# A change to a kernel

A Trainium2 kernel in raw Bass. Each change is traced through the code before it is run; then its result is given, and at the end why.

## The inputs

From the reference program:

~~~python
D_MODEL = 1024
BATCH = 1
SEQ = 2048
DEPTH = 1
DEC_BATCH = 8
DEC_SEQ = 8
PAST_LEN = 16384
PAGE_SIZE = 128
D_MIX = D_MODEL
HEAD_DIM = 64
W_CONV = D_MIX // 4
W_GMLP = D_MIX // 2
W_POOL = D_MIX - W_CONV - W_GMLP
N_GMLP_HEADS = W_GMLP // HEAD_DIM
POOL_WINDOWS = (2, 4, 8, 16)
N_POOL_GROUPS = len(POOL_WINDOWS)
POOL_GROUP_DIM = W_POOL // N_POOL_GROUPS
CONV_WIDTH = 3
CONV_BUF = CONV_WIDTH - 1
POOL_BUF = max(POOL_WINDOWS) - 1
CHUNK = 128
D_FF = 4 * D_MODEL
D_IN_PROJ = 3 * W_CONV + 2 * W_GMLP + W_POOL
DEEPNORM_ALPHA = (2.0 * DEPTH) ** 0.25
DEEPNORM_BETA = (8.0 * DEPTH) ** -0.25
LN_EPS = 1e-5
kernel_name = "hymba_conv_gmlp_pool_deepnorm_adaln_step"
_drawn_inputs = setup_inputs
def setup_inputs(seed: int = 0) -> dict:
    key = jax.random.key(seed)
    ks = jax.random.split(key, 24)
    def nrm(k, shape, scale=1.0):
        return jax.random.normal(k, shape, jnp.float32) * scale
    return {
        "x_prompt": nrm(ks[0], (BATCH, SEQ, D_MODEL)),
        "x_sample": nrm(ks[1], (DEC_BATCH, DEC_SEQ, D_MODEL)),
        "c_prompt": nrm(ks[2], (BATCH, D_MODEL)),
        "c_sample": nrm(ks[3], (DEC_BATCH, D_MODEL)),
        "state_conv": nrm(ks[4], (DEPTH, DEC_BATCH, CONV_BUF, W_CONV)),
        "state_pool": nrm(ks[5], (DEPTH, DEC_BATCH, POOL_BUF, W_POOL)),
        "w_ada": nrm(ks[6], (DEPTH, D_MODEL, 6 * D_MODEL), 0.5 * D_MODEL ** -0.5),
        "b_ada": nrm(ks[7], (DEPTH, 6 * D_MODEL), 0.01),
        "w_in": nrm(ks[8], (DEPTH, D_MODEL, D_IN_PROJ), D_MODEL ** -0.5),
        "conv_w": nrm(ks[9], (DEPTH, CONV_WIDTH, W_CONV), CONV_WIDTH ** -0.5),
        "sgu_g": 1.0 + nrm(ks[10], (DEPTH, W_GMLP), 0.1),
        "sgu_b": nrm(ks[11], (DEPTH, W_GMLP), 0.01),
        "w_s": nrm(ks[12], (DEPTH, N_GMLP_HEADS, CHUNK, CHUNK), CHUNK ** -0.5),
        "b_s": 1.0 + nrm(ks[13], (DEPTH, N_GMLP_HEADS, CHUNK), 0.1),
        "pool_w": nrm(ks[14], (DEPTH, N_POOL_GROUPS, POOL_GROUP_DIM, POOL_GROUP_DIM), POOL_GROUP_DIM ** -0.5),
        "pool_scale": 1.0 + nrm(ks[15], (DEPTH, W_POOL), 0.1),
        "w_out": nrm(ks[16], (DEPTH, D_MIX, D_MODEL), DEEPNORM_BETA * D_MIX ** -0.5),
        "ln1_g": 1.0 + nrm(ks[17], (DEPTH, D_MODEL), 0.1),
        "ln1_b": nrm(ks[18], (DEPTH, D_MODEL), 0.01),
        "w_up": nrm(ks[19], (DEPTH, D_MODEL, D_FF), D_MODEL ** -0.5),
        "w_down": nrm(ks[20], (DEPTH, D_FF, D_MODEL), DEEPNORM_BETA * D_FF ** -0.5),
        "ln2_g": 1.0 + nrm(ks[21], (DEPTH, D_MODEL), 0.1),
        "ln2_b": nrm(ks[22], (DEPTH, D_MODEL), 0.01),
    }
def setup_inputs(seed=0):
    import zlib
    import numpy as np
    out = dict(_drawn_inputs(seed))
    spreads = {}
    factors = {'b_ada': 3.207,
     'sgu_b': 5.525,
     'b_s': 4.395,
     'pool_scale': 8.0,
     'ln1_b': 5.796,
     'ln2_b': 5.699}
    for name, (base, spread) in spreads.items():
        noise = np.random.default_rng([zlib.crc32(name.encode()), seed]).standard_normal(out[name].shape)
        drawn = base * np.exp(spread * noise) if base else spread * noise
        out[name] = __import__('jax').numpy.asarray(drawn.astype(out[name].dtype))
    for name, factor in factors.items():
        out[name] = (out[name] * factor).astype(out[name].dtype)
    return out
~~~

## The kernel

This version passes the check below. Parts that the changes do not touch are left out, as marked.

~~~python
from contextlib import ExitStack
import concourse.bass as bass
from concourse import mybir
F32 = mybir.dt.float32
F32R = mybir.dt.float32r
I32 = mybir.dt.int32
ACT = mybir.ActivationFunctionType
ALU = mybir.AluOpType
P = 128
D = 1024
KD = D // P
SEQ = 2048
GT = 512
SUPERS = SEQ // GT
NB, DT = 8, 8
ST = NB * DT
W_CONV, W_GMLP, W_POOL = 256, 512, 256
FF = 4 * D
HEADS = 8
HALF = D // 2
COL_B, COL_C, COL_X = 0, W_CONV, 2 * W_CONV
COL_U = 3 * W_CONV
COL_V = COL_U + W_GMLP
# ... lines 24 to 29 left out
SH1, SC1, G1, SH2, SC2, G2 = range(6)
# ... lines 31 to 46 left out
def mlp_order():
    out = [("U", 0, i) for i in range(4)]
    for b in range(1, ALL_BLOCKS):
# ... lines 50 to 52 left out
        elif b == LAST:
# ... lines 54 to 91 left out
N_ADA = 24
ADA_COLS = 6 * D // N_ADA
ADA_FIRST = 2 * D // ADA_COLS
def ada_col(u):
# ... lines 96 to 101 stand in the diff
    return 80 + 64 * s
N_PRE = 3 + 2 + 2 + 1 + 1 + 2 + 1
def bcast(ap, n):
    return ap.partition_broadcast(n)
# ... lines 106 to 142 left out
def ada_pieces_after(f):
    return [ADA_FIRST + 2 * f, ADA_FIRST + 2 * f + 1] if f < 4 else [ADA_FIRST + 4 + f]
def mixer_stages(s, vector):
# ... lines 146 to 152 left out
    elif vector or first:
# ... lines 154 to 157 left out
    if first:
        out, u = [], ADA_FIRST
# ... lines 160 to 169 left out
def decoder_layer_kernel(nc, x_prompt, x_sample, c_prompt, c_sample, state_conv, state_pool,
                         w_ada, b_ada, w_in, conv_w, sgu_g, sgu_b, w_s, b_s, pool_w, pool_scale,
                         w_out, ln1_g, ln1_b, w_up, w_down, ln2_g, ln2_b,
                         y_prompt, y_sample, o_conv_p, o_pool_p, o_conv_s, o_pool_s, o_v_s,
                         mod_rows, x_norm, w_mix):
    ctx = ExitStack()
    with ctx:
        ctx.enter_context(nc.allow_non_contiguous_dma(reason="small tables turned by the DMA, once"))
        def sb(name, shape, dt=F32):
            return ctx.enter_context(nc.sbuf_tensor(name, shape, dt))
        def sem(name):
            return ctx.enter_context(nc.semaphore(name))
        ARENA = 18432 + 20480
        arena0 = (nc.sbuf_base + 31) // 32 * 32
        sb("arena", [P, ARENA // 4])
        used = {"mixer": 0, "mlp": 0}
        def at(phase, name, shape, dt=F32):
            n = 4
            for k in shape[1:]:
                n *= k
            off = used[phase]
            used[phase] += n
            assert used[phase] <= ARENA and n % 32 == 0
            return nc.alloc_sbuf_tensor_at(name, shape, dt, offset=arena0 + off)
        spl = at("mixer", "spl", [P, 2, 2, GT + ST], F32R)
        wsT = at("mixer", "wsT", [P, 2, HEADS, P], F32R)
        wsS = at("mixer", "wsS", [P, 2, HEADS, ST], F32R)
        pwT = at("mixer", "pwT", [P, 2, 2, P], F32R)
# ... lines 198 to 203 stand in the diff
        rows = at("mlp", "rows", [P, 3, D])
        G2_ROW, LN_G, LN_B = range(3)
        W = sb("w_hilo", [P, SLOTS, 2, D], F32R)
        raw = sb("w_raw", [P, RAW, D])
        hA = sb("hA", [P, 2, KD, GT + ST], F32R)
        mix0 = (nc.sbuf_base + 31) // 32 * 32
        sb("mix_place", [P, 2 * KD * (GT + ST)])
# ... lines 211 to 213 left out
        xt = sb("xt", [P, 5, D])
        acc = sb("acc", [P, 5, D])
        ident = sb("ident", [P, P])
        modT = sb("modT", [P, 6 * KD, 1 + NB])
        scale2 = sb("scale2", [P, KD, 1 + NB])
        bias2 = sb("bias2", [P, KD, 1 + NB])
        gs = sb("gs", [P, D])
        htmp = sb("htmp", [P, 2, GT + ST])
        convw = sb("convw", [P, 2, 3])
        pscale = sb("pscale", [P, 2])
        sgu_gT = sb("sgu_gT", [P, 4])
        invw = sb("invw", [P, 2])
        invtab = sb("invtab", [P, 2, 16])
        zcarry = sb("zcarry", [P, 2, CONV_BUF])
        pcarry = sb("pcarry", [P, 2, POOL_BUF])
        zstate = sb("zstate", [P, 2, NB * CONV_BUF])
# ... lines 230 to 236 stand in the diff
        flat = acc[:, :, :].rearrange("p t d -> p (t d)")
        off = [0]
        def scratch(n):
            off[0] += n
            assert off[0] <= 5 * D
# ... lines 242 to 253 left out
        prep, w_s_rows, c_rows = acc[:, 2:4, :], g1row, xs[:, 0, :]
        next_rows = [gs[:, :], xt[:, 4, :], rows[:, LN_G, :], rows[:, LN_B, :]]
        mix_buf = [xt[:, 4, :], gs[:, :]]
# ... lines 257 to 264 left out
        s_c = sem("s_c")
        s_pre = sem("s_pre")
        x0_loaded = sem("x0_loaded")
        ada_in = [sem(f"ada_in{i}") for i in range(4)]
        ada_mm = sem("ada_mm")
# ... lines 270 to 276 stand in the diff
        s_fence = sem("s_fence")
        s_cT = sem("s_cT")
        s_ident = sem("s_ident")
        xs_split = sem("xs_split")
        xs_tr = sem("xs_tr")
        s_silu = sem("s_silu")
# ... lines 283 to 290 left out
        s_chain = sem("s_chain")
# ... lines 292 to 371 left out
            return [(ps[:, bank, 0:n], 0), (ps[:, bank + 1, 0:GT - n], n),
                    (ps[:, bank + 1, GT - n:n], None)]
        def ada_buffer(u):
# ... lines 375 to 382 stand in the diff
            return x[:, part, a:b, :].rearrange("p k n -> p (k n)")
        def sample_hid(f, part):
            return hid_s[:, f // 4 % 2, f % 4, ST * part:ST * part + ST]
        def n_rows(s, t):
            return x_norm[s * GT + P * t:s * GT + P * t + rows_of(t), :]
        block = ctx.enter_context(nc.Block())
        @block.sync
# ... lines 390 to 418 stand in the diff
                         state_conv[0].rearrange("b r c -> (b r) c")).then_inc(s_pre, 16)
            sp.dma_start(htmp[0:NB * POOL_BUF, 1, 0:W_POOL],
                         state_pool[0].rearrange("b r c -> (b r) c")).then_inc(s_pre, 16)
            for half in range(2):
                sp.dma_start(gate_tab[64 * half:64 * half + 64, :, :],
                             bcast(b_s[0].rearrange("(q two) i -> two q i", two=2)[half], 64)
# ... lines 425 to 430 left out
            sp.dma_start(lnT[:, 0, :], ln1_g[0].rearrange("(k p) -> p k", p=P)).then_inc(s_pre, 16)
            sp.dma_start(lnT[:, 1, :], ln1_b[0].rearrange("(k p) -> p k", p=P)).then_inc(s_pre, 16)
# ... lines 433 to 439 stand in the diff
            for g in range(4):
                q, c = 64 * (g % 2), g // 2
# ... lines 442 to 450 left out
            def slab(g, free=True):
# ... lines 452 to 454 left out
                if g < MLP0:
                    n = g % MIX_SLABS
                    if n < SLAB_FM:
                        src, k = w_in_v[:, 2 * n:2 * n + 2, COL_V:COL_V + W_GMLP], 2
                    elif n < SLAB_O:
                        col = FM_COLS[n - SLAB_FM]
                        src, k = w_in_v[:, :, col:col + P], KD
                    else:
                        h, pair = (n - SLAB_O) // 4, O_PAIRS[(n - SLAB_O) % 4]
                        src, k = w_out_v[:, pair[0]:pair[0] + 2, HALF * h:HALF * h + HALF], 2
                    dst = raw[:, slot, :].rearrange("p (k n) -> p k n", k=k)
                else:
                    kind, b, i = MLP_ORDER[g - MLP0]
                    k, B = b % BLOCKS, FACTOR_B[i] if kind == "K" else None
                    dst = raw[:, slot, :]
                    if kind == "U":
                        dst = dst.rearrange("p (k n) -> p k n", k=KD)
                        src = w_up_v[:, :, P * (4 * k + i):P * (4 * k + i) + P]
                    elif kind == "P":
                        src = w_down_v[:, 4 * k + i, :]
                    elif B >= T1:
                        src = w_mix[B - T1, k]
                    else:
                        dst = dst.rearrange("p (q n) -> p q n", q=2)
                        col = HALF if B == B22 else 0
                        src = w_pair_v[:, k, :, 0 if B == B11 else 1, col:col + HALF]
                sp.dma_start(dst, src).then_inc(raw_loaded[slot], 16)
# ... lines 482 to 486 left out
            def weight_mix(g):
                for c, (after, buf) in enumerate(MIX_JOBS):
                    turn = [x for _, x in MIX_JOBS[0:c]].count(buf)
                    b, q, cols = mix_view(c)
                    if g == after + 2:
                        sp.wait_ge(mix_made, c + 1)
                        sp.dma_start(w_mix[:, b, :, HALF * q + cols.start:HALF * q + cols.stop].rearrange(
                                         "k p n -> p k n"),
                                     mix_buf[buf].rearrange("p (k n) -> p k n", k=4)).then_inc(mix_stored[buf], 16)
                for c, (after, buf) in enumerate(MIX_JOBS):
                    turn = [x for _, x in MIX_JOBS[0:c]].count(buf)
                    b, q, cols = mix_view(c)
                    if g == after:
                        if turn:
                            sp.wait_ge(mix_stored[buf], 16 * turn)
                        elif buf == 0:
                            sp.wait_ge(xs_tr, 1)
                        else:
                            sp.wait_ge(ada_tr, N_ADA)
                        for i in range(2):
                            sp.dma_start(mix_buf[buf][:, HALF * i:HALF * i + HALF].rearrange("p (d n) -> p d n", d=2),
                                         w_pair_v[:, b, q, i, :].rearrange("p (d n) -> p d n", d=2)[:, :, cols]
                                         ).then_inc(mix_in[buf], 16)
            def stage(e, t):
                if t >= 2 or e > 1:
                    sp.wait_ge(xt_tr, 4 * (e - 1) + t - 1)
                if e < SUPERS:
                    src = x_prompt[0, e * GT + P * t:e * GT + P * t + P, :]
                else:
                    src = n_rows(0, t)
                sp.dma_start(xs[:, t % 2, :], src).then_inc(stage_in[t % 2], 16)
# ... lines 518 to 521 left out
            def load_gs(which):
                for b in range(NB):
                    sp.dma_start(gs[DT * b:DT * b + DT, :],
                                 bcast(mod_rows[1 + b, which * D:which * D + D], DT)).then_inc(gs_loaded, 16)
# ... lines 526 to 532 left out
            def store_y(s, t):
                if s < SUPERS - 1:
                    sp.wait_ge(y_ready, 4 * s + t + 1)
                elif t >= 2:
# ... lines 537 to 539 left out
                if t < 4:
                    dst = y_prompt[0, s * GT + P * t:s * GT + P * t + P, :]
                else:
# ... lines 543 to 552 stand in the diff
                    ada_piece(n + 3)
                slab(n, free=n >= RAW)
            sp.wait_ge(x_split, 8)
            sp.dma_start(g1row[:, 0:W_GMLP], bcast(sgu_b[0], P)).then_inc(bias_in, 16)
            for f in range(N_FM):
# ... lines 558 to 562 left out
                    ada_piece(u[1])
                if f == 6:
                    stage(1, 0)
# ... lines 566 to 577 stand in the diff
            slab(23)
            for s in range(1, SUPERS):
                for n in range(MIX_SLABS):
# ... lines 581 to 586 left out
                    if n == 7 and s == SUPERS - 1:
# ... lines 588 to 590 left out
                        for i, row in enumerate((sgu_g, sgu_b)):
                            sp.dma_start(xs[0:ST, 1, W_GMLP * i:W_GMLP * i + W_GMLP], bcast(row[0], ST)
                                         ).then_inc(sgu_rows, 16)
                    if n == 15 and s == SUPERS - 1:
                        sp.wait_ge(v_rows, 1)
                        sp.dma_start(o_v_s[0].rearrange("b t c -> (b t) c"), gs[0:ST, 0:W_GMLP]
                                     ).then_inc(v_stored, 16)
                        sp.wait_ge(v_stored, 16)
                        load_gs(G1)
# ... lines 600 to 608 left out
            def next_n(s, t):
                if t >= 2:
                    sp.wait_ge(x1_ready, 4 * s + 4)
                elif s:
                    sp.wait_ge(n_tr, KD * s)
                elif t == 0:
# ... lines 615 to 624 left out
            def load_ln(g, b):
                sp.dma_start(rows[:, LN_G, :], bcast(g[0], P)).then_inc(rows_loaded, 16)
                sp.dma_start(rows[:, LN_B, :], bcast(b[0], P)).then_inc(rows_loaded, 16)
            for n, (kind, b, i) in enumerate(MLP_ORDER):
# ... lines 629 to 632 left out
                if s == 0:
                    if (r, i) == (1, 2):
                        store_n(SUPERS - 1)
                    if (r, i) == (2, 1):
                        sp.wait_ge(n_stored, 64 * SUPERS + 16)
                        sp.dma_start(rows[:, G2_ROW, :], bcast(mod_rows[0, G2 * D:G2 * D + D], P)
                                     ).then_inc(rows_loaded, 16)
                        load_ln(ln1_g, ln1_b)
                    if (r, i) == (2, 3):
                        sp.wait_ge(st_rows, 8)
                        for dst, k, q in STATES:
                            sp.dma_start(dst, gs[0:k, 2 * P * q:2 * P * q + 2 * P]).then_inc(st_stored, 16)
# ... lines 645 to 661 left out
                else:
                    if (r, i) == (1, 1):
                        load_gs(G2)
# ... lines 665 to 674 left out
        def _(pool):
            count = [0]
            def step(ins):
# ... lines 678 to 683 stand in the diff
            for m in (ln_now, ln_end):
                step(pool.memset(m[0][:, :, :], 1.0))
            pool.memset(prep[:, :, :], 0.0).then_inc(s_prep, 1)
            step(pool.memset(zcarry[:, :, :], 0.0))
            step(pool.memset(pcarry[:, :, :], 0.0))
            for g, w in enumerate(WINDOWS):
                q, c = 64 * (g % 2), g // 2
                step(pool.memset(invw[q:q + 64, c:c + 1], 1.0 / w))
                step(pool.memset(invtab[q:q + 64, c, :], 1.0 / w))
                for t in range(w - 1):
                    step(pool.memset(invtab[q:q + 64, c, t:t + 1], 1.0 / (t + 1)))
# ... lines 695 to 705 left out
            step(pool.affine_select(out=v, in_=v, compare_op=ALU.is_ge, fill=0.0,
                                    base=0, pattern=[[0, HEADS], [1, ST]], channel_multiplier=-1))
            step(pool.tensor_copy(wsS[0:ST, 0, :, :], v))
            step(pool.tensor_tensor(wsS[0:ST, 1, :, :], v, wsS[0:ST, 0, :, :], ALU.subtract))
            v = prep[:, 0, 0:2 * P].rearrange("p (c n) -> p c n", c=2)
            step(pool.tensor_copy(pwT[:, 0, :, :], v))
            step(pool.tensor_tensor(pwT[:, 1, :, :], v, pwT[:, 0, :, :], ALU.subtract))
            v = prep[:, 1, :].rearrange("p (h i) -> p h i", h=HEADS)
            step(pool.affine_select(out=v, in_=v, compare_op=ALU.is_ge, fill=0.0,
                                    base=0, pattern=[[0, HEADS], [1, P]], channel_multiplier=-1))
            step(pool.tensor_copy(wsT[:, 0, :, :], v))
# ... lines 717 to 724 left out
            def weight_mix(c, buf):
                pool.wait_ge(mix_in[buf], 32 * ([x for _, x in MIX_JOBS[0:c]].count(buf) + 1))
                b11, b12, b21, b22 = (mix_buf[buf][:, Q * k:Q * k + Q] for k in range(4))
                step(pool.tensor_tensor(b11, b12, b11, ALU.subtract))
                step(pool.tensor_tensor(b12, b22, b12, ALU.subtract))
                step(pool.tensor_tensor(b22, b22, b11, ALU.subtract))
                pool.tensor_tensor(b21, b21, b22, ALU.subtract).then_inc(mix_made, 1)
            def end_rows(t, n):
# ... lines 733 to 738 left out
                pool.tensor_tensor(x, x, rows[0:rows_of(t), LN_B, :], ALU.add).then_inc(y_pool, 1)
# ... lines 740 to 745 left out
            for g in range(2, N_SLABS):
                lo_part(g)
                for c, (after, buf) in enumerate(MIX_JOBS):
                    if g == after - 1:
                        weight_mix(c, buf)
# ... lines 751 to 753 left out
                    gate_acc(s, t)
            for n, t in enumerate((3, 2, 4)):
                end_rows(t, n + 1)
# ... lines 757 to 763 stand in the diff
                act.wait_ge(raw_loaded[g % RAW], (g // RAW + 1) * 16)
                if free:
                    act.wait_ge(slab_used, g - SLOTS + 1)
                act.activation(W[:, g % SLOTS, 0, :], raw[:, g % RAW, :], ACT.Copy).then_inc(hi_done, 1)
            def x0_affine(k):
                act.wait_ge(x0_tr, k + 1)
                act.wait_ge(ada_T, 2 * (k // 2) + 2)
                if k >= 2:
                    act.wait_ge(x_split, k - 1)
                act.activation(htmp[:, k % 2, 0:GT], ps[:, 2 * (k % 2), :], ACT.Identity,
                               bias=modT[:, SH1 * KD + k, 0:1], scale=modT[:, SC1 * KD + k, 0:1]
                               ).then_inc(x_tmp, 1)
            def x_affine(e, t):
# ... lines 777 to 779 left out
                for half in range(2):
                    for q in range(4):
                        k = 4 * half + q
                        tile = ps[:, set_banks(e, t)[half], P * q:P * q + P]
                        if e < SUPERS:
                            shift, scale = modT[:, SH1 * KD + k, 0:1], modT[:, SC1 * KD + k, 0:1]
# ... lines 786 to 798 left out
            def relu2(b, i, nt):
# ... lines 800 to 802 left out
                elif b == LAST and i:
                    act.wait_ge(hid_ready, 3 * pair - 1)
                elif pair:
# ... lines 806 to 877 left out
            for kind, b, i in MLP_ORDER:
                s = b // BLOCKS
                if kind == "U":
# ... lines 881 to 883 left out
                    elif b == LAST:
# ... lines 885 to 900 left out
        def _(pe):
            def mm3(out, w_hi, w_lo, x_hi, x_lo, start, stop):
                pe.matmul(out, w_hi, x_hi, start=start, stop=False)
# ... lines 904 to 932 stand in the diff
            for c in range(2):
                pe.transpose(ps[:, 5, 16 * c:16 * c + 16], htmp[0:16, 0, P * c:P * c + P], ident[0:16, 0:16])
            for c in range(2):
                pe.transpose(ps[:, 5, 128 + 120 * c:128 + 120 * c + 120],
                             htmp[0:120, 1, P * c:P * c + P], ident[0:120, 0:120])
            for h in range(HEADS):
                ins = pe.transpose(ps[:, 6 + h // 4, P * (h % 4):P * (h % 4) + P],
                                   w_s_rows[:, P * h:P * h + P], ident[:, :])
# ... lines 941 to 958 left out
                        ins.then_inc(v_done, 1)
                ins.then_inc(slab_used, 1)
# ... lines 961 to 966 stand in the diff
                ins.then_inc(x0_tr, 1)
            def ada_next(u):
# ... lines 969 to 980 left out
            ada_turn(ADA_FIRST - 1)
# ... lines 982 to 984 left out
            pe.wait_ge(ada_T, ADA_FIRST)
            for k in range(KD):
                ins = pe.transpose(ps[:, 1 + 2 * (k // 4), P * (k % 4):P * (k % 4) + ST],
                                   xt[0:ST, 4, P * k:P * k + P], ident[0:ST, 0:ST])
# ... lines 989 to 1006 left out
            def x_transposes(e, t):
                src = xs[:, t % 2, :]
                pe.wait_ge(stage_in[t % 2], 16 * (2 * (e - 1) + t // 2 + 1))
                if e < SUPERS and t < 2:
                    pe.wait_ge(fm_evac, N_FM * (e - 1) + (12 if t or e == 1 else 10))
                    if e == 1 and t == 0:
                        pe.wait_ge(ada_T, N_ADA)
                elif e == SUPERS and t == 0:
                    pe.wait_ge(fm_evac, N_FM * SUPERS)
                elif t:
                    pe.wait_ge(x_split, 8 * e + 2 * (t - 2 if e < SUPERS else t - 1) + 2)
                for k in range(KD):
                    ins = pe.transpose(ps[:, set_banks(e, t)[k // 4], P * (k % 4):P * (k % 4) + P],
                                       src[:, P * k:P * k + P], ident[:, :])
                ins.then_inc(xt_tr, 1)
            def mixer(s):
# ... lines 1023 to 1027 left out
                for stage in mixer_stages(s, False):
                    if stage[0] == "F":
# ... lines 1030 to 1033 left out
                        elif s:
# ... lines 1035 to 1038 left out
                    elif stage[0] == "B":
# ... lines 1040 to 1048 left out
                    elif stage[0] == "S":
# ... lines 1050 to 1199 left out
            def n_transposes(s, k):
# ... lines 1201 to 1203 left out
                elif s == 0:
                    pe.wait_ge(h2s_split, 1)
                for t in range(4):
                    ins = pe.transpose(ps[:, 2 + k % 2, P * t:P * t + P], next_rows[t][:, P * k:P * k + P],
                                       ident[:, :])
                ins.then_inc(n_tr, 1)
            def sample_transposes():
                pe.wait_ge(xn_dve, 2 * SUPERS + 1)
                pe.wait_ge(st_rows, 8)
                for k in range(KD):
                    ins = pe.transpose(ps[:, 2, ST * k:ST * k + ST], xt[0:ST, 4, P * k:P * k + P],
                                       ident[0:ST, 0:ST])
                ins.then_inc(h2s_tr, 1)
            def state_transposes():
                for c in range(2):
                    for q, a in enumerate((zlast[:, c, 0:CONV_BUF], zlast[:, c, CONV_BUF:],
                                           plast[:, c, 0:POOL_BUF], plast[:, c, POOL_BUF:])):
                        ins = pe.transpose(ps[0:a.shape[1], 2 + c, P * q:P * q + P], a, ident[:, :])
                ins.then_inc(st_tr, 1)
            for kind, b, i in MLP_ORDER:
                if kind == "U":
                    up(b, i)
                elif kind == "K":
# ... lines 1227 to 1236 left out
        def _(dve):
            local = [0]
            def step(ins):
                ins.then_inc(s_chain, 1)
                local[0] += 1
            def sync():
                dve.wait_ge(s_chain, local[0])
            def do(ins):
                step(ins)
                sync()
# ... lines 1247 to 1270 stand in the diff
            def rsqrt(a, b, ln):
                mv, rstd, rtmp = ln
                var, y, u = mv[:, a:b, 1], rstd[:, a:b], rtmp[:, a:b]
                do(dve.tensor_scalar(var, var, EPS, None, ALU.add))
                do(dve.tensor_scalar(y.bitcast(I32), var.bitcast(I32), 1, None, ALU.logical_shift_right))
                do(dve.tensor_scalar(y.bitcast(I32), y.bitcast(I32), -1.0, RSQRT_MAGIC, ALU.mult, ALU.add))
                for _ in range(3):
                    do(dve.tensor_tensor(u, y, y, ALU.mult))
                    do(dve.scalar_tensor_tensor(u, u, -0.5, var, ALU.mult, ALU.mult))
                    do(dve.scalar_tensor_tensor(y, u, 1.5, y, ALU.add, ALU.mult))
            def sums(t, i, x):
                step(dve.bn_stats(st[0:rows_of(t), t, i, :], x))
            def mean_var(t, n, ln):
# ... lines 1284 to 1286 left out
                step(dve.bn_aggr(ln[0][0:r, t, :], st[0:r, t, 0:n, :].rearrange("p a b -> p (a b)")))
# ... lines 1288 to 1291 left out
            def scale_bias(a, b, ln, sem_, value):
                sync()
                rsqrt(a, b, ln)
                signal(dve.scalar_tensor_tensor(ln[2][:, a:b], ln[0][:, a:b, 0], -1.0, ln[1][:, a:b],
# ... lines 1296 to 1299 left out
            def modulate_sample(o, src, mul, add):
                do(dve.tensor_tensor(o, src, mul, ALU.mult))
                do(dve.tensor_tensor(o, o, add, ALU.add))
            def x0_sample():
                dve.wait_ge(xs_tr, 1)
                x = acc[:, 0, 0:KD * ST].rearrange("p (k b t) -> p k b t", k=KD, b=NB)
                for half in range(2):
                    ks = slice(4 * half, 4 * half + 4)
                    src = ps[:, 1 + 2 * half, :].rearrange("p (k n) -> p k n", k=4)[:, :, 0:ST]
                    mul, add = (modT[:, q * KD + 4 * half:q * KD + 4 * half + 4, 1:].unsqueeze(3)
                                .to_broadcast([P, 4, NB, DT]) for q in (SC1, SH1))
                    modulate_sample(x[:, ks], src.rearrange("p k (b t) -> p k b t", b=NB), mul, add)
                x = acc[:, 0, 0:KD * ST].rearrange("p (k n) -> p k n", k=KD)
                signal(split(hA[:, 0, :, GT:GT + ST], hA[:, 1, :, GT:GT + ST], x), xs_split, 1)
            def h2_sample():
                dve.wait_ge(h2s_tr, 1)
                for half in range(2):
                    x = ps[:, 2, 256 * half:256 * half + 256].rearrange("p (k b t) -> p k b t", k=4, b=NB)
                    mul, add = (m[:, 4 * half:4 * half + 4, 1:].unsqueeze(3).to_broadcast([P, 4, NB, DT])
                                for m in (scale2, bias2))
                    modulate_sample(x, x, mul, add)
                x = ps[:, 2, :].rearrange("p (k n) -> p k n", k=KD)
                signal(split(hA[:, 0, :, GT:GT + ST], hA[:, 1, :, GT:GT + ST], x), h2s_split, 1)
            def n_feature(s, k):
                n = KD * (SUPERS + s + 1) + k + 1
                dve.wait_ge(n_high, KD * s + k + 1)
                signal(dve.tensor_tensor(hA[:, 1, k, 0:GT], ps[:, 2 + k % 2, :], hA[:, 0, k, 0:GT], ALU.subtract),
                       x_split, n)
            def x0_feature(k):
                dve.wait_ge(x_tmp, k + 1)
                signal(split(hA[:, 0, k, 0:GT], hA[:, 1, k, 0:GT], htmp[:, k % 2, 0:GT]), x_split, k + 1)
            def x_tile(e, t):
                for half in range(2):
# ... lines 1333 to 1336 left out
                    signal(split(hA[:, 0, ks, tokens(t)], hA[:, 1, ks, tokens(t)], x), x_split, n)
            def v_tile(s, t, pos):
# ... lines 1339 to 1341 left out
                if t == 4:
                    dve.wait_ge(sgu_rows, 32)
                    o = gs[0:r, 0:W_GMLP]
                    do(dve.tensor_tensor(o, v, xs[0:r, 1, 0:W_GMLP], ALU.mult))
                    signal(dve.tensor_tensor(o, o, xs[0:r, 1, W_GMLP:], ALU.add), v_rows, 1)
                signal(split(spl[0:r, pos % 2, 0, 0:W_GMLP], spl[0:r, pos % 2, 1, 0:W_GMLP], v),
                       v_norm, 4 * s + pos + 1)
            def sgu_half(s, t, half, count):
                dve.wait_ge(sgu_done, 8 * s + count)
                r = rows_of(t)
                for a in range(2):
                    pair = 2 * half + a
                    for odd in range(2):
                        q = slice(64 * odd, 64 * odd + 64)
                        src = ps[q, sgu_bank(t, half), (2 * a + odd) * r:(2 * a + odd) * r + r]
                        dst = sg[q, pair, tokens(t)]
                        table = gate_tab[q, pair, 0:r]
                        if t == 4:
                            src = src.rearrange("p (b i) -> p b i", b=NB)
                            dst = dst.rearrange("p (b i) -> p b i", b=NB)
# ... lines 1362 to 1371 left out
            def bias_table():
                for half in range(2):
                    dve.wait_ge(bias_done, half + 1)
                    for odd in range(2):
                        q = slice(64 * odd, 64 * odd + 64)
                        src = ps[q, 0, :].rearrange("p (a h i) -> p a h i", a=2, h=2)[:, :, odd, :]
# ... lines 1378 to 1383 left out
            def copy_pieces(s, f, nt, bank, prompt, sample, other=None):
                ps_ = pieces(bank, nt)
                for n, (src, a) in enumerate(ps_):
                    w = src.shape[1]
                    if a is not None:
                        dst = prompt[:, a:a + w]
                        o = None if other is None else other[:, a:a + w]
                    else:
                        src = src.rearrange("p (b i) -> p b i", b=NB)
                        dst = sample
# ... lines 1394 to 1437 left out
            def pool_fm(s, nt, f, bank):
# ... lines 1439 to 1452 left out
                for z, cut, n, d, shape in seqs:
                    L = POOL_BUF + n
                    A, B = shape(bufA), shape(bufB)
# ... lines 1456 to 1491 left out
            def out_tile(s, nt, h, t):
# ... lines 1493 to 1502 left out
                do(dve.tensor_tensor(o, o, g1row[:, cols] if t < 4 else gs[0:ST, cols], ALU.mult))
                x = xt[0:r, t, cols]
                signal(dve.scalar_tensor_tensor(x, x, ALPHA, o, ALU.mult, ALU.add), o_evac, 8 * s + nt * h + t + 1)
# ... lines 1506 to 1508 left out
            def mixer(s):
# ... lines 1510 to 1535 left out
                for stage in mixer_stages(s, True):
# ... lines 1537 to 1540 left out
                    elif stage[0] == "B":
                        bias_table()
                        some_v(1)
                    elif stage[0] == "S":
# ... lines 1545 to 1550 left out
                    elif stage[0] == "V":
                        some_v(stage[1])
                    elif stage[0] == "A":
                        ada_add(stage[1])
                        if stage[1] > ADA_FIRST:
                            ada_turned(stage[1] - 1)
                    elif stage[0] == "E":
# ... lines 1558 to 1572 left out
                for t in range(nt):
                    out_tile(s, nt, 1, t)
                scale_bias(0, nt, ln_end, o_stats, s + 1)
# ... lines 1576 to 1581 stand in the diff
            do(dve.tensor_copy(pstate[:, :, :], ps[:, 5, 128:368].rearrange("p (c n) -> p c n", c=2)))
            dve.wait_ge(s_prep, 1)
            dve.tensor_copy(prep[:, 1, :].rearrange("p (b n) -> p b n", b=2), ps[:, 6:8, :]).then_inc(s_pret, 1)
# ... lines 1585 to 1593 left out
            ada_turned(ADA_FIRST - 1)
            x0_feature(6)
            x0_feature(7)
            dve.wait_ge(ada_T, ADA_FIRST)
            x0_sample()
            dve.wait_ge(s_prep, 2)
            for s in range(SUPERS):
                mixer(s)
            def low(b, pair, a, k, x, count):
# ... lines 1603 to 1605 left out
                signal(dve.tensor_tensor(flat_part(h, 1, a, k), x, flat_part(h, 0, a, k), ALU.subtract),
# ... lines 1607 to 1616 left out
            def add_pair(b, pair):
# ... lines 1618 to 1620 left out
                do(dve.tensor_tensor(s1, a21, a22, ALU.add))
                step(dve.tensor_tensor(s3, a11, a21, ALU.subtract))
                do(dve.tensor_tensor(s2, s1, a11, ALU.subtract))
                signal(dve.tensor_tensor(s4, a12, s2, ALU.subtract), s_sums, 2 * b + pair + 1)
# ... lines 1625 to 1631 left out
            def first_x1(s, t):
# ... lines 1633 to 1635 left out
                signal(dve.tensor_tensor(x, x, rows[0:r, LN_B, :], ALU.add), x1_ready, 4 * s + t + 1)
            def end_residual(s, t):
# ... lines 1638 to 1640 left out
                do(dve.scalar_tensor_tensor(x, x, ALPHA, acc[0:r, t, :], ALU.mult, ALU.add))
# ... lines 1642 to 1646 left out
            def end_y(s, t):
# ... lines 1648 to 1650 left out
                signal(dve.scalar_tensor_tensor(x, x, ln_end[1][:, t:t + 1], rows[:, LN_B, :],
                                                ALU.mult, ALU.add), y_ready,
                       4 * s + (t + 1 if s < SUPERS - 1 else 2 - t))
            def final(n, t):
                for h in range(2):
# ... lines 1656 to 1660 left out
                    signal(dve.tensor_tensor(x, x, o, ALU.add), d_evac, FINAL_SUMS + j + 1)
# ... lines 1662 to 1673 left out
            def down(b, j):
                for i in range(2):
# ... lines 1676 to 1679 left out
                    a, src = sums_of[j](i), ps[:, product_bank(b, j, i), :]
                    if b % BLOCKS == 0:
                        dve.tensor_copy(a, src).then_inc(d_evac, 1)
                    else:
                        dve.wait_ge(d_evac, sums_done(b - 1, j, i))
                        dve.tensor_tensor(a, a, src, ALU.add).then_inc(d_evac, 1)
# ... lines 1686 to 1799 left out
    args.append(nc.dram_tensor("mod_rows", (1 + NB, 6 * D), F32).ap())
# ... lines 1801 to 1805 left out
~~~

## The check

Each version is built for the chip and then run in the instruction-level simulator with its race detector on. The run must end, and the outputs must be finite and agree with the reference within bounds. A version can fail by a data race, a semaphore race, a deadlock, NaN or inf, wrong values, a read of memory that it has not written, or a refusal by the build. The simulator fills memory that was never written with NaN and refuses most reads of bytes that still belong to an earlier tile.

## Change 1, to the kernel above

~~~diff
--- before.py
+++ after.py
@@ -96,6 +96,10 @@
     if u < ADA_FIRST:
         return (SH1 if u % 2 else SC1) * D + ADA_COLS * (u // 2)
     return ADA_COLS * u
+def is_gate(u):
+    return ada_col(u) // D in (G1, G2)
+def gates_before(u):
+    return sum(is_gate(w) for w in range(u))
 def ln1_loaded(s):
     return 48 + 64 * s
 def ln2_loaded(s):
@@ -198,6 +202,7 @@
         gate_tab = at("mixer", "gate_tab", [P, 4, P])
         g1row = at("mixer", "g1row", [P, D])
         xs = at("mixer", "xs", [P, 2, D])
+        siluT = at("mixer", "siluT", [P, KD, 32])
         hid_b = at("mlp", "hid_b", [P, 2, PRODUCTS, Q], F32R)
         pair_sums = at("mlp", "pair_sums", [P, 4, Q])
         more_sums = at("mlp", "more_sums", [P, 2, D])
@@ -230,7 +235,8 @@
         pstate = sb("pstate", [P, 2, NB * POOL_BUF])
         lnT = sb("lnT", [P, 2, KD])
         st = sb("st", [P, 5, 2, 6])
-        siluT = sb("siluT", [P, KD * (1 + NB)])
+        sel = sb("sel", [P, 1 + NB])
+        biasT = sb("biasT", [P, 6 * KD])
         ln_now = (sb("mv", [P, 5, 2]), sb("rstd", [P, 5]), sb("rtmp", [P, 5]))
         ln_end = (sb("mv_end", [P, 5, 2]), sb("rstd_end", [P, 5]), sb("rtmp_end", [P, 5]))
         ps = ctx.enter_context(nc.psum_tensor("ps", [P, 8, 512], F32))
@@ -270,7 +276,10 @@
         ada_row = sem("ada_row")
         ada_tr = sem("ada_tr")
         ada_T = sem("ada_T")
-        ada_out = [sem(f"ada_out{i}") for i in range(4)]
+        ada_rows_in = [sem(f"ada_rows_in{i}") for i in range(2)]
+        ada_out = [sem(f"ada_out{i}") for i in range(2)]
+        s_biasT = sem("s_biasT")
+        s_sel = sem("s_sel")
         x0_tr = sem("x0_tr")
         s_mod2 = sem("s_mod2")
         s_corner = sem("s_corner")
@@ -375,8 +384,10 @@
             b = (u % 3) if u < ADA_FIRST else (u % 2)
             t = (xt if b < 2 else acc)[:, 2 * (b % 2):2 * (b % 2) + 2, :]
             return t.rearrange("p t (a n) -> p (t a) n", a=4)
-        def ada_bias(u):
-            return gs[0:1 + NB, ADA_COLS * (u % 4):ADA_COLS * (u % 4) + ADA_COLS]
+        def ada_part(u):
+            return gs[:, ADA_COLS * (u % 2):ADA_COLS * (u % 2) + ADA_COLS]
+        def ada_rows(u):
+            return gs[0:1 + NB, ADA_COLS * (2 + u % 2):ADA_COLS * (2 + u % 2) + ADA_COLS]
         def hid(b, pair):
             return hid_b if pair else hid_a[:, b % 2]
         def flat_part(x, part, a, b):
@@ -390,29 +401,30 @@
         def _(sp):
             def ada_weights(u):
                 if u >= 3:
-                    sp.wait_ge(ada_mm, u - 2 if u < ADA_FIRST else u - 1)
+                    sp.wait_ge(ada_mm, 4 * (u - 2 if u < ADA_FIRST else u - 1))
                 sp.dma_start(ada_buffer(u), w_ada_v[:, :, ada_col(u):ada_col(u) + ADA_COLS]
                              ).then_inc(ada_in[u % 4], 16)
-            def ada_bias_in(u):
-                if u >= 4:
-                    sp.wait_ge(ada_tr, u - 3)
-                    sp.wait_ge(ada_out[u % 4], 16 * (u // 4))
-                sp.dma_start(ada_bias(u), bcast(b_ada[0, ada_col(u):ada_col(u) + ADA_COLS], 1 + NB)
-                             ).then_inc(ada_in[u % 4], 16)
+            def ada_rows_load(u):
+                if is_gate(u):
+                    if gates_before(u) >= 2:
+                        sp.wait_ge(ada_out[u % 2], 16 * (gates_before(u) // 2))
+                    sp.dma_start(ada_rows(u), bcast(b_ada[0, ada_col(u):ada_col(u) + ADA_COLS], 1 + NB)
+                                 ).then_inc(ada_rows_in[u % 2], 16)
             def ada_rows_out(u):
-                sp.wait_ge(ada_row, u + 1)
-                sp.dma_start(mod_rows[:, ada_col(u):ada_col(u) + ADA_COLS], ada_bias(u)
-                             ).then_inc(ada_out[u % 4], 16)
+                if is_gate(u):
+                    sp.wait_ge(ada_T, u + 1)
+                    sp.dma_start(mod_rows[:, ada_col(u):ada_col(u) + ADA_COLS], ada_rows(u)
+                                 ).then_inc(ada_out[u % 2], 16)
             def ada_piece(u):
                 ada_weights(u)
                 ada_rows_out(u - 3)
-                ada_bias_in(u)
+                ada_rows_load(u)
             def x0_load(t):
                 sp.dma_start(x0_tile[t], x_prompt[0, P * t:P * t + P, :]).then_inc(x0_loaded, 16)
             sp.dma_start(c_rows[0:1, :], c_prompt).then_inc(s_c, 16)
             sp.dma_start(c_rows[1:1 + NB, :], c_sample).then_inc(s_c, 16)
+            sp.dma_start(gs[0:6 * KD, 0:P], b_ada[0].rearrange("(q p) -> q p", p=P)).then_inc(s_c, 16)
             ada_weights(0)
-            ada_bias_in(0)
             sp.dma_start(w_s_rows[:, :].rearrange("p (h j) -> p h j", h=HEADS),
                          w_s[0].rearrange("h i j -> i h j")).then_inc(s_pre, 16)
             sp.dma_start(htmp[0:NB * CONV_BUF, 0, 0:W_CONV],
@@ -433,7 +445,6 @@
             sp.dma_start(xt[0:ST, 4, :], x_sample.rearrange("b t d -> (b t) d")).then_inc(s_pre, 16)
             for u in range(1, 3):
                 ada_weights(u)
-                ada_bias_in(u)
             x0_load(0)
             x0_load(1)
             sp.wait_ge(s_prep, 1)
@@ -543,10 +554,8 @@
                     dst = y_sample.rearrange("b t d -> (b t) d")
                 sp.dma_start(dst, xt[0:rows_of(t), t, :]).then_inc(y_stored[t], 16)
             ada_weights(3)
-            ada_bias_in(3)
             for n in range(2):
                 slab(n, free=False)
-            ada_rows_out(0)
             ada_piece(4)
             for n in range(2, 9):
                 if n < 7:
@@ -566,12 +575,12 @@
                     stage(1, 1)
             for u in range(N_ADA - 3, N_ADA):
                 ada_rows_out(u)
-            sp.wait_ge(ada_mm, N_ADA)
+            sp.wait_ge(ada_mm, 4 * N_ADA)
             load_residual(0)
             stage(1, 2)
             slab(21)
-            for i in range(4):
-                sp.wait_ge(ada_out[i], 16 * (N_ADA // 4))
+            for i in range(2):
+                sp.wait_ge(ada_out[i], 16 * gates_before(N_ADA) // 2)
             sp.dma_start(g1row[:, :], bcast(mod_rows[0, G1 * D:G1 * D + D], P)).then_inc(g1_loaded, 16)
             stage(1, 3)
             slab(22)
@@ -678,6 +687,7 @@
                 count[0] += 1
                 ins.then_inc(s_pool0, 1)
                 pool.wait_ge(s_pool0, count[0])
+            step(pool.memset(siluT[:, :, :], 0.0))
             step(pool.memset(ident[:, :], 0.0))
             pool.affine_select(out=ident[:, :], in_=ident[:, :], compare_op=ALU.not_equal, fill=1.0,
                                base=0, pattern=[[-1, P]], channel_multiplier=1).then_inc(s_ident, 1)
@@ -757,7 +767,8 @@
         @block.scalar
         def _(act):
             act.wait_ge(s_cT, 1)
-            act.activation(siluT[:, :], ps[:, 0, 0:KD * (1 + NB)], ACT.Silu).then_inc(s_silu, 1)
+            act.activation(siluT[:, :, 0:1 + NB], ps[:, 0, 0:KD * (1 + NB)].rearrange("p (k n) -> p k n", k=KD),
+                           ACT.Silu).then_inc(s_silu, 1)
             def hi_part(g, free=True):
                 if g >= N_SLABS:
                     return
@@ -904,29 +915,36 @@
                 pe.matmul(out, w_hi, x_lo, start=False, stop=False)
                 return pe.matmul(out, w_lo, x_hi, start=False, stop=stop)
             def ada_product(u):
-                pe.wait_ge(ada_in[u % 4], 32 * (u // 4 + 1))
+                pe.wait_ge(ada_in[u % 4], 16 * (u // 4 + 1))
                 if u >= 2:
                     pe.wait_ge(ada_T, u - 1)
                 if u in (ADA_FIRST, ADA_FIRST + 1):
                     pe.wait_ge(xs_split, 1)
                 buf = ada_buffer(u)
                 for k in range(KD):
-                    ins = pe.matmul(ps[0:1 + NB, 1 + 2 * (u % 2), 0:ADA_COLS],
-                                    siluT[:, (1 + NB) * k:(1 + NB) * (k + 1)], buf[:, k, :],
-                                    start=(k == 0), stop=(k == KD - 1))
-                ins.then_inc(ada_mm, 1)
+                    q = 32 * (k % 4)
+                    ins = pe.matmul(ps[q:q + 32, 1 + 2 * (u % 2), 0:ADA_COLS], siluT[:, k, :], buf[:, k, :],
+                                    start=(k < 4), stop=(k >= 4))
+                    if k >= 4:
+                        ins.then_inc(ada_mm, 1)
             def ada_turn(u):
                 pe.wait_ge(ada_row, u + 1)
-                for q in range(2):
-                    ins = pe.transpose(ps[:, 1 + 2 * (u % 2), (1 + NB) * q:(1 + NB) * (q + 1)],
-                                       ada_bias(u)[:, P * q:P * q + P], ident[0:1 + NB, 0:1 + NB])
+                if u == 0:
+                    pe.wait_ge(s_sel, 1)
+                if is_gate(u):
+                    ins = pe.matmul(ps[0:1 + NB, 1 + 2 * (u % 2), 0:ADA_COLS], sel[:, :], ada_part(u),
+                                    start=True, stop=True)
+                else:
+                    for q in range(2):
+                        ins = pe.matmul(ps[:, 1 + 2 * (u % 2), (1 + NB) * q:(1 + NB) * (q + 1)],
+                                        ada_part(u)[:, P * q:P * q + P], sel[:, :], start=True, stop=True)
                 ins.then_inc(ada_tr, 1)
-            pe.wait_ge(s_c, 32)
+            pe.wait_ge(s_c, 48)
             pe.wait_ge(s_ident, 1)
             for k in range(KD):
-                ins = pe.transpose(ps[:, 0, (1 + NB) * k:(1 + NB) * (k + 1)],
-                                   c_rows[0:1 + NB, P * k:P * k + P], ident[0:1 + NB, 0:1 + NB])
-            ins.then_inc(s_cT, 1)
+                pe.transpose(ps[:, 0, (1 + NB) * k:(1 + NB) * (k + 1)],
+                             c_rows[0:1 + NB, P * k:P * k + P], ident[0:1 + NB, 0:1 + NB])
+            pe.transpose(ps[:, 0, P:P + 6 * KD], gs[0:6 * KD, 0:P], ident[0:6 * KD, 0:6 * KD]).then_inc(s_cT, 1)
             pe.wait_ge(s_silu, 1)
             ada_product(0)
             pe.wait_ge(s_pre, 16 * N_PRE)
@@ -961,6 +979,8 @@
             def x0_transposes(k):
                 if k >= 2:
                     pe.wait_ge(x_tmp, k - 1)
+                elif k == 0:
+                    pe.wait_ge(s_biasT, 1)
                 for t in range(4):
                     ins = pe.transpose(ps[:, 2 * (k % 2), P * t:P * t + P],
                                        x0_tile[t][:, P * k:P * k + P], ident[:, :])
@@ -1247,24 +1267,37 @@
             def signal(ins, sem_, value):
                 ins.then_inc(sem_, 1)
                 dve.wait_ge(sem_, value)
+            def bias_turned():
+                dve.wait_ge(s_ident, 1)
+                do(dve.tensor_tensor(sel[:, :], ident[:, 0:1 + NB], ident[:, 32:33 + NB], ALU.add))
+                do(dve.tensor_tensor(sel[:, :], sel[:, :], ident[:, 64:65 + NB], ALU.add))
+                dve.tensor_tensor(sel[:, :], sel[:, :], ident[:, 96:97 + NB], ALU.add).then_inc(s_sel, 1)
+                dve.wait_ge(s_cT, 1)
+                do(dve.tensor_copy(biasT[:, :], ps[:, 0, P:P + 6 * KD]))
+                do(dve.tensor_scalar(biasT[:, SC1 * KD:SC1 * KD + KD], biasT[:, SC1 * KD:SC1 * KD + KD], 1.0, None,
+                                     ALU.add))
+                signal(dve.tensor_scalar(biasT[:, SC2 * KD:SC2 * KD + KD], biasT[:, SC2 * KD:SC2 * KD + KD], 1.0,
+                                         None, ALU.add), s_biasT, 1)
             def ada_add(u):
-                dve.wait_ge(ada_mm, u + 1)
-                dve.tensor_tensor(ada_bias(u), ps[0:1 + NB, 1 + 2 * (u % 2), 0:ADA_COLS], ada_bias(u),
-                                  ALU.add).then_inc(ada_row, 1)
+                dve.wait_ge(ada_mm, 4 * u + 4)
+                dve.tensor_copy(ada_part(u), ps[:, 1 + 2 * (u % 2), 0:ADA_COLS]).then_inc(ada_row, 1)
             def ada_turned(u):
                 dve.wait_ge(ada_tr, u + 1)
+                if is_gate(u):
+                    dve.wait_ge(ada_rows_in[u % 2], 16 * (gates_before(u) // 2 + 1))
+                    rows_ = ada_rows(u)
+                    dve.tensor_tensor(rows_, ps[0:1 + NB, 1 + 2 * (u % 2), 0:ADA_COLS], rows_,
+                                      ALU.add).then_inc(ada_T, 1)
+                    return
                 q = ada_col(u) // P
                 dst, src = modT[:, q:q + 2, :], ps[:, 1 + 2 * (u % 2), 0:2 * (1 + NB)].rearrange(
                     "p (q n) -> p q n", q=2)
-                if q // KD == SC1:
-                    dve.tensor_scalar(dst, src, 1.0, None, ALU.add).then_inc(ada_T, 1)
-                else:
-                    dve.tensor_copy(dst, src).then_inc(ada_T, 1)
+                dve.tensor_tensor(dst, src, biasT[:, q:q + 2].unsqueeze(2).to_broadcast([P, 2, 1 + NB]),
+                                  ALU.add).then_inc(ada_T, 1)
             def second_modulation():
                 dve.wait_ge(ada_T, N_ADA)
                 sh2, sc2 = (modT[:, q * KD:q * KD + KD, :] for q in (SH2, SC2))
                 lng, lnb = (lnT[:, i, :].unsqueeze(2).to_broadcast([P, KD, 1 + NB]) for i in range(2))
-                do(dve.tensor_scalar(sc2, sc2, 1.0, None, ALU.add))
                 do(dve.tensor_tensor(scale2[:, :, :], sc2, lng, ALU.mult))
                 do(dve.tensor_tensor(bias2[:, :, :], sc2, lnb, ALU.mult))
                 signal(dve.tensor_tensor(bias2[:, :, :], bias2[:, :, :], sh2, ALU.add), s_mod2, 1)
@@ -1576,6 +1609,7 @@
                 for t in range(2, nt):
                     x = xt[0:rows_of(t), t, :]
                     signal(normalise(x, x, t, ln_end), xn_dve, 2 * s + t - 1)
+            bias_turned()
             ada_add(0)
             dve.wait_ge(s_prepe, 1)
             do(dve.tensor_copy(zstate[:, :, :], ps[:, 5, 0:32].rearrange("p (c n) -> p c n", c=2)))
~~~

### Trace

1. The hunks in order.
   - `is_gate` and `gates_before` are new helpers over `ada_col`.
   - `siluT` moves into the mixer arena as [P, 8, 32]; `sel` and `biasT` are new.
   - Semaphores: `ada_out` shrinks from 4 to 2; `ada_rows_in` (2), `s_biasT` and `s_sel` are added.
   - `ada_bias` becomes `ada_part` (gs columns 0:512, two slots) and `ada_rows` (gs[0:9, 512:1024], two slots).
   - SP: `ada_mm` waits are scaled by 4, row loads and stores happen for gates only, and `b_ada` is loaded into gs[0:48, 0:128] on `s_c`.
   - SP: the separate bias loads and `ada_rows_out(0)` go; the tail waits change.
   - Pool zeroes `siluT`; the activation writes columns 0:9 of each k.
   - PE: `ada_product` uses four column tiles of banks 1 and 3; `ada_turn` multiplies by `sel`; the bias is transposed into bank 0; `x0_transposes(0)` waits on `s_biasT`.
   - DVE: `bias_turned` is new, `ada_add` is a copy, `ada_turned` adds the bias, and `second_modulation` loses its +1.

2. Does the arena still hold the mixer tiles? In bytes: spl 9216, wsT 8192, wsS 4096, pwT 2048, gate_tab 2048, g1row 4096, xs 8192, which is 37888. The new `siluT` is 8*32*4 = 1024, for 38912. ARENA is 18432 + 20480 = 38912, so the assertion holds exactly. Outside the arena, 288 bytes go and 36 + 192 come in.

3. Is `siluT` written before it is read, and are its two writers ordered? Pool does `step(pool.memset(siluT...))` and waits for it, then makes `ident` and raises `s_ident`. PE waits on `s_ident`, transposes, and raises `s_cT`; the activation waits on `s_cT`. Columns 9:32 stay zero. The order is carried by semaphores throughout.

4. Is the tiled product legal? k = 0..3 writes partitions 0, 32, 64, 96 with `start=(k < 4)`; k = 4..7 adds to the same quadrants. The Trainium skill's PSUM page states that `first_mm` clears the bank only on the quadrants written, so four groups in one bank on four quadrants are independent. M is 32, so a quadrant is filled exactly. The four k >= 4 matmuls each increment `ada_mm`, so product u ends at 4u + 4, which is what `ada_add` waits for.

5. Do the weight buffers keep their guard? For u = 3 the wait is 4*1, product 0 done, and both use buffer 0. For u = 8 the wait is 4*7, products 0..6; buffer 0 was last used by u = 6. For u = 23 the wait is 4*22, products 0..21; u = 21 had that buffer. `ada_in[u % 4]` now gets 16 per use and PE waits `16 * (u // 4 + 1)`. These agree.

6. `sel` sums identity columns 0:9, 32:41, 64:73 and 96:105, so column n has ones at partitions n, 32+n, 64+n, 96+n. `ada_part` times `sel` therefore adds the four quadrants. `sel` is finished before `s_sel`, which `ada_turn(0)` awaits. SC1 and SC2 biases get +1 once in `biasT`, replacing the two removed additions.

7. Is the early use of gs ordered? `gs[0:48, 0:128]` arrives under `s_c`, PE waits 48, transposes, and raises `s_cT`. `bias_turned` waits on `s_cT` before `ada_add(0)` writes `ada_part(0)`. That is ordered. Bank 0 is released to `x0_transposes(0)` by `s_biasT`.

8. Which units are gates? ADA_COLS is 256 and ADA_FIRST is 8. Units 0..7 are SC1 or SH1. `ada_col(8)` = 2048, so units 8..11 are G1, and 20..23 are G2. `gates_before` gives 0, 1, 2, 3 at 8..11 and 4, 5, 6, 7 at 20..23. The final wait is 16*8/2 = 64 on each `ada_out`, four stores each, which agrees.

9. Can the two-slot row ring turn over? The load does: `if gates_before(u) >= 2: sp.wait_ge(ada_out[u % 2], 16 * (gates_before(u) // 2))`. For u = 8 and 9 there is no wait. For u = 10 it is `sp.wait_ge(ada_out[0], 16)`. The only increment of `ada_out[0]` up to there must come from `ada_rows_out(8)`, the first even gate. Who issues it, and when?

10. `ada_piece(u)` runs `ada_weights(u)`, then `ada_rows_out(u - 3)`, then `ada_rows_load(u)`. So:
    - `ada_piece(10)`: weights 10, `ada_rows_out(7)`, which does nothing as 7 is no gate, then the load of 10 waiting for `ada_out[0]` >= 16.
    - `ada_piece(11)`: weights 11, `ada_rows_out(8)`, the store that would give that 16.

    Both are on the SP queue, and a DMA's wait is executed by the issuing sequencer, as the Trainium skill's DMA page says. The SP stops inside piece 10 and never reaches piece 11.

11. Could an unprinted line issue `ada_rows_out(8)` earlier? Printed calls use piece 4, then 5..9 in the slab loop via `ada_piece(n + 3)`. Later pieces come through calls such as `ada_piece(u[1])` in partly left-out lines that the diff does not alter. In the old program each unit's store had to occur once: the total waited for was `16 * (N_ADA // 4)` per semaphore, with 0 explicit, 1..20 from pieces 4..23 and 21..23 from the tail loop. So unit 8's store belongs to piece 11, and the old ring of four with a lag of three was satisfied: piece 10 needed the store of unit 6, issued in piece 9. The new ring of two is shorter than the lag of three. Stepping at u = 22 meets the same pattern: it needs unit 20's store, issued in piece 23.

12. What follows from the stop? Weights 10 were issued, but weights 11 and all later slabs are not. PE stalls at `ada_in[3]` for product 11 if nothing earlier holds it, DVE then waits on `ada_mm`, and no engine other than SP can raise `ada_out[0]`.

13. Weighing: space, tiling, counts and early ordering close in steps 2 to 8. The SP waiting on a store queued behind its own wait happens on every schedule, before any output is complete. The forecast is a hang at `ada_rows_load(10)`.

Verdict before the run: it deadlocks (chance of passing: 3 in 100).

### Result

The version failed with a data race.

~~~text
PsumBankConflict: PSUM bank conflict (core 0): Activation READ(ps) and the earlier DVE READ(ps) both use PSUM bank 0, partitions 0-31, and nothing orders them: the earlier instruction is DVE instruction #4 and engine Activation is only synchronized with DVE instructions through #0.
Prior Instruction I-17910 : DVE TensorCopy wait:S[s_cT]>=1 out=[dt.float32@biasT_set:[[48, 128], [1, 48]]] in=[dt.float32@ps_set+128:[[4096, 128], [1, 48]]]  update:S[s_chain]++1
Current Instruction I-3217 : ACT Activation wait:S[s_cT]>=1 out=[dt.float32@siluT_56_set:[[256, 128], [32, 8], [1, 9]]] in=[dt.float32@ps_set:[[4096, 128], [1, 72]], 0, 1, 0] func=ActivationFunctionType.Silu  update:S[s_silu]++1
~~~

## Trying a fix

The message pairs two readers of PSUM bank 0: ACT's Silu over columns 0:72 and DVE's `biasT` copy over columns 128:176. Both wait only for `s_cT` >= 1, so neither follows the other. Step 7 orders each reader after PE, not the readers against each other. The change's new transpose into `ps[:, 0, P:P + 6 * KD]` set this off. DVE must wait for `s_silu`, which ACT raises after its read and after `s_cT`; the Silu itself keeps its place.

Step 10's hang stands behind this. Piece 10 waits for unit 8's store, queued in piece 11. The load therefore moves behind the store that frees its slot: piece u loads row u - 1 after store u - 3, and the tail loads row 23 after store 21.

~~~diff
--- before.py
+++ after.py
@@ -419,5 +419,5 @@
                 ada_weights(u)
                 ada_rows_out(u - 3)
-                ada_rows_load(u)
+                ada_rows_load(u - 1)
             def x0_load(t):
                 sp.dma_start(x0_tile[t], x_prompt[0, P * t:P * t + P, :]).then_inc(x0_loaded, 16)
@@ -576,4 +576,5 @@
             for u in range(N_ADA - 3, N_ADA):
                 ada_rows_out(u)
+                ada_rows_load(u + 2)
             sp.wait_ge(ada_mm, 4 * N_ADA)
             load_residual(0)
@@ -1273,5 +1274,5 @@
                 do(dve.tensor_tensor(sel[:, :], sel[:, :], ident[:, 64:65 + NB], ALU.add))
                 dve.tensor_tensor(sel[:, :], sel[:, :], ident[:, 96:97 + NB], ALU.add).then_inc(s_sel, 1)
-                dve.wait_ge(s_cT, 1)
+                dve.wait_ge(s_silu, 1)
                 do(dve.tensor_copy(biasT[:, :], ps[:, 0, P:P + 6 * KD]))
                 do(dve.tensor_scalar(biasT[:, SC1 * KD:SC1 * KD + KD], biasT[:, SC1 * KD:SC1 * KD + KD], 1.0, None,
~~~

The two bank 0 reads become ordered through `s_silu`, and `s_biasT` then releases the bank to PE. Row 10 loads after store 8, row 23 after store 21; units 24 and 25 are no gates, so `ada_rows_load` skips them. Each row still arrives before the `ada_turned` that its store awaits. The risk is a left-out stage order that makes `ada_T` late, or another fault so far hidden. A pass is likely. Chance of passing: 77 in 100.

The patched version passed the check.

The run confirms that the patched version meets the check; it was not run on a chip. The wait on `s_silu` cures the bank conflict. The two row-load hunks were not tested alone, and the hang was shown by no run; it rests partly on left-out `ada_piece` calls. "Step 7 orders each reader after PE" is false: step 3 gives ACT's wait.

## Why change 1 failed

The rule is in both the message and the Trainium skill's PSUM page: two different engines may not access one bank and 32-partition quadrant at once, reads against reads and disjoint columns included. In the original kernel nothing in the printed lines had DVE read bank 0 at that point: the bias came as rows in `gs`.

A chip can meet this fault: that page measured ScalarE-read against VectorE-read raising `PSUM_COLLISION`, with readers mostly getting wrong data, when the accesses overlap. Both reads wait for the same semaphore and nothing else orders them, so they can overlap; this was not run on a chip.

The trace in hindsight. Step 7 stopped short. It closed with "Bank 0 is released to `x0_transposes(0)` by `s_biasT`", having ordered PE's writes against DVE's read and the later overwrite. It never set DVE's read beside ACT's. Step 3 saw the activation's wait but only checked `siluT`.

The stop in steps 9 to 11 is a different fault, which no run showed: the checker ended earlier, and the patched version changed both places at once. It is likely real, as the printed `ada_piece` puts the load of unit 10 before the store of unit 8 that it needs, though part of the calls stands in left-out lines. Step 13 is false where it carried the gap of step 7 on: it counted early ordering as closed and forecast only the stop, although the bank conflict comes at the start of the kernel.

To carry over. When a change adds or moves a PSUM access, list every engine's accesses to that bank and quadrant, reads included and whatever the columns, and check that something orders each pair that comes from two different engines.
